# A change to a kernel

A Trainium2 kernel in Tile. Each change is traced through the code before it is run; then its result is given, and at the end why.

## The inputs

From the reference program:

~~~python
D_MODEL = 2048
BATCH = 1
SEQ = 256
DEPTH = 1
MIX_WIDTH = D_MODEL
ATTN_HEAD_DIM = 128
ATTN_WIDTH = MIX_WIDTH // 2
ATTN_HEADS = ATTN_WIDTH // ATTN_HEAD_DIM
MOBA_BLOCK = 256
MOBA_TOPK = 3
MOBA_QCHUNK = 32
REL_BUCKETS = 32
REL_MAX_DIST = 128
SSM_WIDTH = MIX_WIDTH - ATTN_WIDTH
SSM_HEAD_DIM = 64
SSM_HEADS = SSM_WIDTH // SSM_HEAD_DIM
SSM_GROUPS = 2
SSM_HEADS_PER_GROUP = SSM_HEADS // SSM_GROUPS
SSM_STATE = 128
SSM_CONV = 4
SSM_CHUNK = 128
SSM_CONV_CH = SSM_WIDTH + 2 * SSM_GROUPS * SSM_STATE
IN_COLS = 3 * ATTN_WIDTH + SSM_WIDTH + SSM_CONV_CH + SSM_HEADS
FFN_HIDDEN = 256 * (-(-8 * D_MODEL // (3 * 256)))
FFN_CONV = 3
NORM_EPS = 1e-6
NEG = -1e30
kernel_name = 'hybrid_moba_ssd_convffn'
_drawn_inputs = setup_inputs
def setup_inputs(seed: int = 0) -> dict:
    key = jax.random.key(seed)
    ks = jax.random.split(key, 18)
    f32 = jnp.float32
    def normal(k, shape, scale):
        return jax.random.normal(k, shape, f32) * scale
    def gain(k, width):
        return 1.0 + normal(k, (DEPTH, width), 0.02)
    x = normal(ks[0], (BATCH, SEQ, D_MODEL), 1.0)
    rel_bias = normal(ks[1], (REL_BUCKETS, ATTN_HEADS), 0.5)
    ln_mix_pre = gain(ks[2], D_MODEL)
    w_in = normal(ks[3], (DEPTH, D_MODEL, IN_COLS), D_MODEL ** -0.5)
    ssm_conv_w = normal(ks[4], (DEPTH, SSM_CONV, SSM_CONV_CH), SSM_CONV ** -0.5)
    ssm_conv_b = normal(ks[5], (DEPTH, SSM_CONV_CH), 0.02)
    dt0 = jnp.exp(jax.random.uniform(ks[6], (DEPTH, SSM_HEADS), f32, math.log(1e-3), math.log(1e-1)))
    dt_bias = dt0 + jnp.log(-jnp.expm1(-dt0))
    a_log = jnp.log(jax.random.uniform(ks[7], (DEPTH, SSM_HEADS), f32, 1.0, 16.0))
    d_skip = 1.0 + normal(ks[8], (DEPTH, SSM_HEADS), 0.1)
    ssm_norm_w = gain(ks[9], SSM_WIDTH)
    w_out = normal(ks[10], (DEPTH, MIX_WIDTH, D_MODEL), MIX_WIDTH ** -0.5)
    ln_mix_post = gain(ks[11], D_MODEL)
    ln_ffn_pre = gain(ks[12], D_MODEL)
    w_ffn_up = normal(ks[13], (DEPTH, D_MODEL, 2 * FFN_HIDDEN), D_MODEL ** -0.5)
    ffn_conv_w = normal(ks[14], (DEPTH, FFN_CONV, 2 * FFN_HIDDEN), FFN_CONV ** -0.5)
    ffn_conv_b = normal(ks[15], (DEPTH, 2 * FFN_HIDDEN), 0.02)
    w_ffn_down = normal(ks[16], (DEPTH, FFN_HIDDEN, D_MODEL), FFN_HIDDEN ** -0.5)
    ln_ffn_post = gain(ks[17], D_MODEL)
    return {'x': x, 'rel_bias': rel_bias, 'ln_mix_pre': ln_mix_pre, 'w_in': w_in,
            'ssm_conv_w': ssm_conv_w, 'ssm_conv_b': ssm_conv_b, 'dt_bias': dt_bias, 'a_log': a_log,
            'd_skip': d_skip, 'ssm_norm_w': ssm_norm_w, 'w_out': w_out, 'ln_mix_post': ln_mix_post,
            'ln_ffn_pre': ln_ffn_pre, 'w_ffn_up': w_ffn_up, 'ffn_conv_w': ffn_conv_w,
            'ffn_conv_b': ffn_conv_b, 'w_ffn_down': w_ffn_down, 'ln_ffn_post': ln_ffn_post}
def setup_inputs(seed=0):
    import zlib
    import numpy as np
    out = dict(_drawn_inputs(seed))
    spreads = {}
    factors = {'ssm_norm_w': 3.671,
     'ln_mix_post': 3.532,
     'ln_ffn_pre': 3.511,
     'ffn_conv_b': 3.477,
     'ln_ffn_post': 4.892}
    for name, (base, spread) in spreads.items():
        noise = np.random.default_rng([zlib.crc32(name.encode()), seed]).standard_normal(out[name].shape)
        drawn = base * np.exp(spread * noise) if base else spread * noise
        out[name] = jnp.asarray(drawn.astype(out[name].dtype))
    for name, factor in factors.items():
        out[name] = (out[name] * factor).astype(out[name].dtype)
    return out
~~~

## The kernel

This version passes the check below. Parts that the changes do not touch are left out, as marked.

~~~python
from contextlib import ExitStack
import numpy as np
import concourse.bass as bass
import concourse.tile as tile
from concourse import mybir
from concourse._compat import with_exitstack
F32 = mybir.dt.float32
F32R = mybir.dt.float32r
I32 = mybir.dt.int32
AF = mybir.ActivationFunctionType
ALU = mybir.AluOpType
AX = mybir.AxisListType
PSUM = bass.MemoryType.PSUM
DRAM = bass.MemoryType.DRAM
P = 128
D = 2048
S = 256
NT = S // P
KT = D // P
H = 8
SH = 16
SG = 2
FF = 5632
NF = FF // P
HALF = NF // 2
EPS = 1e-6
NEG = -1e30
QSCALE = 128.0 ** -0.5
UE = 1024
RELW = 384
RAWB = 4
SPLB = 4
C3 = 88 + 24
V_MIXPOST, V_FFNPRE, V_FFNPOST, V_HEADS = 0, D, 2 * D, 3 * D
def f32(ap):
    return ap.bitcast(F32)
class Weights:
    def __init__(self, nc, pool, units):
        self.nc, self.pool, self.units = nc, pool, units
# ... lines 40 to 58 left out
    def take(self):
        while not self.ready:
            self.fetch()
        return self.ready.pop(0)
@with_exitstack
def decoder_layer(ctx, tc, x, xT, win, wdt, wout, wup, wdown, relb, vec, cols, mconv, fconv,
# ... lines 65 to 67 left out
    pers = ctx.enter_context(tc.tile_pool(name="pers", bufs=1))
# ... lines 69 to 71 left out
    aux = nc.gpsimd.dma_start
    def row_bcast(off, n):
        return bass.AP(tensor=vec.tensor, offset=vec.offset + off, ap=[[0, P], [1, n]])
    def psum(name):
        return msc.tile([P, 512], F32, name=name, tag="m")
    def tok(t):
        return slice(t * P, (t + 1) * P)
    def chunk(c):
        return slice(c * 512, (c + 1) * 512)
    def mean_rsqrt(src, inv):
        w = src.shape[-1]
        a, y, q, r = (pers.tile([P, w], F32, name="rs" + n, tag=f"rs{n}{w}", bufs=4)
                      for n in "ayqr")
        nc.vector.tensor_scalar(a, src, inv, EPS, op0=ALU.mult, op1=ALU.add)
        nc.gpsimd.tensor_tensor(y, a, mhalf[:, :w], op=ALU.pow)
        nc.vector.tensor_tensor(q, y, y, op=ALU.mult)
        nc.vector.tensor_tensor(q, q, a, op=ALU.mult)
        nc.vector.tensor_scalar(q, q, -0.5, 1.5, op0=ALU.mult, op1=ALU.add)
        nc.vector.tensor_tensor(r, y, q, op=ALU.mult)
        return r
    def row_sum_rsqrt(parts, n):
        a = pers.tile([P, 1], F32, name="rsum", tag="rsum", bufs=4)
        nc.vector.tensor_reduce(a, parts, axis=AX.X, op=ALU.add)
        return mean_rsqrt(a, 1.0 / n)
    def along_tokens(dst, rs):
        ps = psum("prb")
        for t in range(NT):
            nc.tensor.transpose(ps[:, tok(t)], rs[t].to_broadcast([P, P]), ident)
        nc.scalar.copy(dst, ps[:, :S])
    def square_sum(dst, src):
        junk = pers.tile([P, 512], F32, name="junk", tag="junk", bufs=1)
        nc.scalar.activation(junk, src, AF.Square, accum_out=dst)
    def split_evac(dst, k, ts, ps):
        hi, lo = dst[0][:, k, ts], dst[1][:, k, ts]
        nc.scalar.copy(hi, ps)
        nc.vector.tensor_tensor(lo, ps, f32(hi), op=ALU.subtract)
    def split_scaled(dst, k, ts, src, w):
        hi, lo = dst[0][:, k, ts], dst[1][:, k, ts]
        nc.scalar.activation(hi, src, AF.Copy, scale=w)
        nc.vector.scalar_tensor_tensor(lo, src, w, f32(hi), op0=ALU.mult, op1=ALU.subtract)
    def cols_part(ps, w, aT, k, j):
        ah, al = aT
        s = tok(j)
# ... lines 115 to 133 stand in the diff
            for j in range(8):
# ... lines 135 to 141 stand in the diff
        return [acc.tile([P, 512], F32, name="pa", tag="a") for _ in range(NT)]
    def rows_part(ps, w, aT, k0, t, first, last):
        ah, al = aT
        for j in range(2):
            s = chunk(j)
            a, b = ah[:, k0 + j, tok(t)], al[:, k0 + j, tok(t)]
# ... lines 148 to 183 stand in the diff
    nc.scalar.activation(warm, mhalf, AF.Exp)
    rbc = pers.tile([P, S], F32, name="rbc", tag="rbc", bufs=1)
    hT = [pers.tile([P, KT, S], F32R, name=f"h{c}", tag="h", bufs=2) for c in "hl"]
    with ExitStack() as mctx:
        mx = mctx.enter_context(tc.tile_pool(name="mx", bufs=1))
        mT = [mx.tile([P, KT, S], F32R, name=f"m{c}") for c in "hl"]
        with ExitStack() as actx:
            ax = actx.enter_context(tc.tile_pool(name="ax", bufs=1))
            dr = actx.enter_context(tc.tile_pool(name="dr", bufs=1, space=DRAM))
# ... lines 193 to 199 left out
            ws.fetch()
            load_x(4, 4)
            for _ in range(3):
                ws.fetch()
            load_x(8, 8)
            hv = ax.tile([P, 3, SH], F32, name="hv")
            nc.sync.dma_start(out=hv, in_=row_bcast(V_HEADS, 48))
            wdr = ax.tile([P, KT, SH], F32, name="wdr")
# ... lines 208 to 244 stand in the diff
            aneg = ax.tile([P, SH], F32, name="aneg")
            nc.scalar.activation(aneg, hv[:, 1, :], AF.Exp)
# ... lines 247 to 302 stand in the diff
                    nc.vector.scalar_tensor_tensor(c[:, sh:], u[:, :S - sh], wv[:, 3 - sh:4 - sh],
                                                   c[:, sh:], op0=ALU.mult, op1=ALU.add)
# ... lines 305 to 435 stand in the diff
                                 stop=True)
                pm = ax.tile([P, 3 * P], F32, name="pm", tag="pm", bufs=3)
                parts = (slice(0, S), slice(S, S + P))
                nc.vector.tensor_tensor(pm[:, :S], lg[:, :S], bias[:, h, :], op=ALU.add)
                nc.vector.tensor_tensor(pm[:, S:], lg[:, S:S + P], bias[:, h, P:], op=ALU.add)
                st = ax.tile([P, 4], F32, name="st", tag="st", bufs=2)
                for i, p in enumerate(parts):
                    nc.vector.tensor_reduce(st[:, i:i + 1], pm[:, p], axis=AX.X, op=ALU.max)
                nc.vector.tensor_scalar(st[:, :2], st[:, :2], -1.0, None, op0=ALU.mult)
                for i, p in enumerate(parts):
                    nc.scalar.activation(pm[:, p], pm[:, p], AF.Exp, bias=st[:, i:i + 1],
                                         accum_out=st[:, 2 + i:3 + i])
                nc.vector.reciprocal(st[:, 2:], st[:, 2:])
# ... lines 449 to 459 stand in the diff
                split_evac(mT, h, slice(0, S), po[:, :S])
            for h in range(H):
                pq = col_psum()
                cols_tile(pq, hT)
                qT = ax.tile([P, S], F32, name="qT", tag="qk", bufs=4)
                nc.vector.scalar_tensor_tensor(qT, pq, QSCALE, rbc, op0=ALU.mult, op1=ALU.mult)
                pk = col_psum()
# ... lines 467 to 473 stand in the diff
            aux(out=xt[:, t, :], in_=x[0, tok(t), :])
        px = mctx.enter_context(tc.tile_pool(name="px", bufs=1))
        wpost = px.tile([P, D], F32, name="wpost")
        aux(out=wpost, in_=row_bcast(V_MIXPOST, D))
        lnrow = px.tile([P, D], F32, name="lnrow")
        aux(out=lnrow, in_=row_bcast(V_FFNPRE, D))
        own = [px.tile([P, 4, UE], F32R, name=f"own{c}") for c in "hl"]
        ws.place.update({C3 + i: (own[0][:, i, :], own[1][:, i, :]) for i in range(4)})
        ss = [[pers.tile([P, 4], F32, name=f"ss{n}{t}") for t in range(NT)] for n in range(3)]
        h2 = [pers.tile([P, KT, S], F32R, name=f"h2{c}", tag="h", bufs=2) for c in "hl"]
        def post(c):
            def fn(t, ps):
# ... lines 486 to 517 stand in the diff
    wpo = fp.tile([P, D], F32, name="wpo")
    aux(out=wpo, in_=row_bcast(V_FFNPOST, D))
    gT = [fp.tile([P, HALF, S], F32R, name=f"g{c}", tag=f"g{c}") for c in "hl"]
    fa = pers.tile([P, NT, D], F32, name="fa", tag="mm", bufs=1)
    rb2 = pers.tile([P, S], F32, name="rb2", tag="rbc", bufs=1)
    def conv_ffn(f, ps):
        wv = fcv[:, f, :]
        u, c = (fp.tile([P, S], F32, name="cf" + n, tag="cf", bufs=8) for n in "uc")
        nc.vector.tensor_tensor(u, ps, rb2, op=ALU.mult)
        nc.scalar.activation(c, u, AF.Identity, scale=wv[:, 2:3], bias=wv[:, 3:4])
        for sh in (1, 2):
            nc.vector.scalar_tensor_tensor(c[:, sh:], u[:, :S - sh], wv[:, 2 - sh:3 - sh],
                                           c[:, sh:], op0=ALU.mult, op1=ALU.add)
        return c
    def fdone(half, c):
        def fn(t, ps):
# ... lines 534 to 543 left out
            for q in range(4):
                cs = chunk(q)
                x1 = xt[:, t, cs]
                if q == 1:
                    nc.scalar.activation(fa[:, t, cs], fa[:, t, cs], AF.Copy, scale=r)
                    nc.gpsimd.tensor_tensor(x1, x1, fa[:, t, cs], op=ALU.add)
                else:
                    nc.vector.scalar_tensor_tensor(x1, fa[:, t, cs], r, x1, op0=ALU.mult,
# ... lines 552 to 582 stand in the diff
    return np.ascontiguousarray(a.transpose(3, 0, 2, 1, 4)).reshape(-1, P, UE)
def _rows_units(w):
    k, n = w.shape
    a = w.reshape(k // 256, 2, P, n // 512, 512)
    return np.ascontiguousarray(a.transpose(3, 0, 2, 1, 4)).reshape(n // 512, k // 256, P, UE)
def _one_hot():
    n = np.arange(256)
    nf = np.maximum(n, 1).astype(np.float32)
    large = 16 + (np.log(nf / np.float32(16)) / np.float32(np.log(8.0)) * np.float32(16)).astype(np.int32)
    bucket = np.where(n < 16, n, np.minimum(large, 31))
    oh = np.zeros((33, RELW), np.float32)
    for m in range(RELW):
        d = 255 - m
        oh[bucket[d] if d >= 0 else 32, m] = 1.0
# ... lines 597 to 607 stand in the diff
    from concourse.bass_utils import run_bass_kernel_spmd
    a = {n: np.asarray(v) for n, v in inputs.items()}
    w_in, w_out, w_up, w_down = (a[n][0] for n in ("w_in", "w_out", "w_ffn_up", "w_ffn_down"))
    def cols(w):
        return _cols_units(w)
    def rows(w):
# ... lines 614 to 632 left out
    arrays = {
        "x": a["x"],
        "xT": np.ascontiguousarray(a["x"][0].reshape(S, KT, P).transpose(2, 1, 0)),
        "win": win,
        "wdt": wdt,
        "wout": wout,
        "wup": wup,
        "wdown": wdown,
        "relb": np.concatenate([a["rel_bias"], np.full((1, H), NEG, f4)]),
# ... lines 642 to 648 stand in the diff
        "onehot": _one_hot(),
    }
    nc = bacc.Bacc("TRN2", target_bir_lowering=False, num_devices=1)
    args, feed = [], {}
    for name, arr in arrays.items():
        arr = np.ascontiguousarray(arr)
        feed[f"in_{name}_dram"] = arr
        args.append(nc.dram_tensor(f"in_{name}_dram", arr.shape, mybir.dt.from_np(arr.dtype),
                                   kind="ExternalInput").ap())
    args.append(nc.dram_tensor("out_0_dram", (1, S, D), F32, kind="ExternalOutput").ap())
# ... lines 659 to 662 left out
~~~

## The check

Each version is built for the chip and then run in the instruction-level simulator with its race detector on. The run must end, and the outputs must be finite and agree with the reference within bounds. A version can fail by a data race, a semaphore race, a deadlock, NaN or inf, wrong values, a read of memory that it has not written, or a refusal by the build. The simulator fills memory that was never written with NaN and refuses most reads of bytes that still belong to an earlier tile. Tile gives a tile its slot at its first write; tiles of one tag take their slots in the order in which the code first writes them, while other ready work may be reordered; a deadlock over slots is found when the kernel is built.

## Change 1, to the kernel above

~~~diff
--- before.py
+++ after.py
@@ -115,19 +115,30 @@
         nc.tensor.matmul(ps, w[0][:, s], ah[:, k, :], start=(k == 0), stop=False)
         nc.tensor.matmul(ps, w[0][:, s], al[:, k, :], start=False, stop=False)
         nc.tensor.matmul(ps, w[1][:, s], ah[:, k, :], start=False, stop=(k == KT - 1))
+    pending = []
+    def defer(units, fn, *args):
+        pending.append([units, fn, args])
+    def tick():
+        ws.fetch()
+        for p in pending:
+            p[0] -= 1
+        due = [p for p in pending if p[0] <= 0]
+        pending[:] = [p for p in pending if p[0] > 0]
+        for _, fn, args in due:
+            fn(*args)
     def cols_tile(ps, aT):
         for u in range(2):
             w = ws.take()
             for j in range(8):
                 cols_part(ps, w, aT, u * 8 + j, j)
-            ws.fetch()
+            tick()
     def cols_group(pss, aT):
         for u in range(2):
             for ps in pss:
                 w = ws.take()
                 for j in range(8):
                     cols_part(ps, w, aT, u * 8 + j, j)
-                ws.fetch()
+                tick()
     def cols_pair(pss, aT):
         for u in range(2):
             w = [ws.take() for _ in pss]
@@ -135,7 +146,7 @@
                 for i, ps in enumerate(pss):
                     cols_part(ps, w[i], aT, u * 8 + j, j)
             for _ in pss:
-                ws.fetch()
+                tick()
     def col_psum():
         return acc.tile([P, 512], F32, name="pa", tag="a")[:, :S]
     def chunk_psums():
@@ -148,36 +159,44 @@
             nc.tensor.matmul(ps, a, w[0][:, s], start=(first and j == 0), stop=False)
             nc.tensor.matmul(ps, a, w[1][:, s], start=False, stop=False)
             nc.tensor.matmul(ps, b, w[0][:, s], start=False, stop=(last and j == 1))
-    def rows_chunk(pss, aT, kts, first=True, last=True, stagger=0, done=None):
+    def rows_chunk(pss, aT, kts, first=True, last=True, done=None):
         n = len(kts)
-        for i in range(n - stagger):
+        for i in range(n):
             w = ws.take()
             for t in range(NT):
                 rows_part(pss[t], w, aT, kts[i], t, first and i == 0, last and i == n - 1)
-            ws.fetch()
-        tail = [ws.take() for _ in range(stagger)]
-        for t in range(NT):
-            half = stagger // 2
-            order = list(range(stagger)) if t == 0 else (list(range(half, stagger))
-                                                         + list(range(half)))
+            tick()
+        if done:
+            for t in range(NT):
+                done(t, pss[t])
+    def rows_staggered(pss, aT, kts, done, late):
+        n = len(kts) - 8
+        for i in range(n):
+            w = ws.take()
+            for t in range(NT):
+                rows_part(pss[t], w, aT, kts[i], t, i == 0, False)
+            tick()
+        tail = [ws.take() for _ in range(8)]
+        for t, order in ((0, range(8)), (1, (4, 5, 6, 7, 0, 1, 2, 3))):
             for o, j in enumerate(order):
-                i = n - stagger + j
-                rows_part(pss[t], tail[j], aT, kts[i], t, first and n == stagger and o == 0,
-                          last and o == stagger - 1)
-                if t == NT - 1 and j >= half:
-                    ws.fetch()
-            if done:
-                done(t, pss[t])
+                rows_part(pss[t], tail[j], aT, kts[n + j], t, n == 0 and o == 0, o == 7)
+                if t == 1:
+                    if j >= 4:
+                        tick()
+                    if o == late[0]:
+                        late[1]()
+            done(t, pss[t])
     ws = Weights(nc, wp, [win[i] for i in range(win.shape[0])]
                  + [wout[i] for i in range(wout.shape[0])]
                  + [w for half in range(2)
                     for w in [wup[half * 88 + i] for i in range(88)]
                     + [wdown[half * 44 + i] for i in range(44)]])
-    cst = pers.tile([P, 4, P], F32, name="cst")
-    ident, flip, tri, negm = (cst[:, i, :] for i in range(4))
+    cstt = pers.tile([P, 4 * P + SH], F32, name="cst")
+    ident, flip, tri, negm = (cstt[:, i * P:(i + 1) * P] for i in range(4))
+    fold = cstt[:2 * SH, 4 * P:]
     ones = tri[:, P - 1:P]
-    cw = pers.tile([P, 24], F32, name="cw")
-    lnm, nw = cw[:, :KT], cw[:, KT:]
+    cw = pers.tile([P, 40], F32, name="cw")
+    lnm, lnf, nw = cw[:, :KT], cw[:, KT:2 * KT], cw[:, 2 * KT:]
     mhalf = pers.tile([P, 2], F32, name="mhalf")
     nc.vector.memset(mhalf, -0.5)
     warm = pers.tile([P, 2], F32, name="warm")
@@ -208,37 +227,37 @@
             nc.sync.dma_start(out=wdr, in_=wdt)
             mch = ax.tile([P, 12, 5], F32, name="mch")
             nc.sync.dma_start(out=mch, in_=mconv)
-            nc.sync.dma_start(out=cst, in_=consts)
+            nc.sync.dma_start(out=cstt, in_=consts)
             rb = ax.tile([33, H], F32, name="rb")
             aux(out=rb, in_=relb)
-            oh = ax.tile([33, RELW], F32, name="oh", tag="t4", bufs=1)
+            oh = ax.tile([33, RELW], F32, name="oh")
             aux(out=oh, in_=onehot)
-            xs = [ax.tile([P, 1024], F32, name=f"xs{t}") for t in range(NT)]
-            xsq = [xs[i].rearrange("p (k c) -> p k c", c=S) for i in range(2)]
             pab = [psum("pab")[:, :S] for _ in range(2)] + [col_psum() for _ in range(2)]
             cols_group(pab, hT)
-            sq = [ax.tile([P, 4, S], F32, name="sq", tag="acsb", bufs=2) for _ in range(2)]
+            wd = ax.tile([P, KT, 2 * SH], F32R, name="wd")
+            nc.scalar.copy(wd[:, :, :SH], wdr)
+            nc.vector.tensor_tensor(wd[:, :, SH:], wdr, f32(wd[:, :, :SH]), op=ALU.subtract)
+            pd = psum("pd")[:2 * SH, :S]
+            for k in range(KT):
+                nc.tensor.matmul(pd, wd[:, k, :], hT[0][:, k, :], start=(k == 0), stop=False)
+                nc.tensor.matmul(pd, wd[:, k, :], hT[1][:, k, :], start=False,
+                                 stop=(k == KT - 1))
+            dsb = ax.tile([2 * SH, S], F32, name="dsb")
+            nc.scalar.copy(dsb, pd)
+            sq = pers.tile([P, 4, 4, S], F32, name="sq", tag="xt", bufs=1)
             for g in range(4):
                 xg = xr[:, g * 4:g * 4 + 4, :]
-                if g < 2:
-                    nc.gpsimd.tensor_tensor(sq[g], xg, xg, op=ALU.mult)
-                else:
-                    nc.gpsimd.tensor_tensor(xsq[g - 2], xg, xg, op=ALU.mult)
-                if g > 0:
-                    s_g = sq[1] if g == 1 else xsq[g - 2]
-                    nc.vector.tensor_tensor(sq[0], sq[0], s_g, op=ALU.add)
-            nc.vector.tensor_tensor(sq[0][:, :2], sq[0][:, :2], sq[0][:, 2:], op=ALU.add)
-            nc.vector.tensor_tensor(sq[0][:, 0], sq[0][:, 0], sq[0][:, 1], op=ALU.add)
-            ms = ax.tile([P, NT], F32, name="ms")
+                nc.gpsimd.tensor_tensor(sq[:, g], xg, xg, op=ALU.mult)
+            for g in range(1, 4):
+                nc.vector.tensor_tensor(sq[:, 0], sq[:, 0], sq[:, g], op=ALU.add)
+            s0 = sq[:, 0]
+            nc.vector.tensor_tensor(s0[:, :2], s0[:, :2], s0[:, 2:], op=ALU.add)
+            nc.vector.tensor_tensor(s0[:, 0], s0[:, 0], s0[:, 1], op=ALU.add)
+            pms = psum("pms")
             for t in range(NT):
-                pms = psum("pms")
-                nc.tensor.matmul(pms[:, :1], sq[0][:, 0, tok(t)], ones, start=True, stop=True)
-                nc.vector.tensor_copy(ms[:, t:t + 1], pms[:, :1])
-            rr = mean_rsqrt(ms, 1.0 / D)
+                nc.tensor.matmul(pms[:, t:t + 1], s0[:, 0, tok(t)], ones, start=True, stop=True)
+            rr = mean_rsqrt(pms[:, :NT], 1.0 / D)
             along_tokens(rbc, [rr[:, t:t + 1] for t in range(NT)])
-            wd = ax.tile([P, KT, 2, SH], F32R, name="wd")
-            nc.scalar.copy(wd[:, :, 0, :], wdr)
-            nc.vector.tensor_tensor(wd[:, :, 1, :], wdr, f32(wd[:, :, 0, :]), op=ALU.subtract)
             rh = ax.tile([P, NT], F32, name="rh")
             nc.vector.tensor_scalar(rh, rr, 0.5, None, op0=ALU.mult)
             nc.vector.tensor_scalar(mch, mch, 0.5, None, op0=ALU.mult)
@@ -247,56 +266,58 @@
             nc.vector.tensor_scalar(aneg, aneg, -1.0, None, op0=ALU.mult)
             def small(name):
                 return ax.tile([P, NT, SH], F32, name=name)
-            pd = [psum("pd").rearrange("p (i c) -> p i c", c=SH) for _ in range(NT)]
-            dxr = small("dxr")
-            for t in range(NT):
-                for k in range(KT):
-                    nc.tensor.matmul(pd[t][:, :2, :], hT[0][:, k, tok(t)], wd[:, k],
-                                     start=(k == 0), stop=False)
-                    nc.tensor.matmul(pd[t][:, 0, :], hT[1][:, k, tok(t)], wd[:, k, 0, :],
-                                     start=False, stop=(k == KT - 1))
-            for t in range(NT):
-                nc.scalar.activation(dxr[:, t, :], pd[t][:, 1, :], AF.Copy)
-                nc.vector.tensor_tensor(dxr[:, t, :], dxr[:, t, :], pd[t][:, 0, :], op=ALU.add)
-                nc.vector.scalar_tensor_tensor(dxr[:, t, :], dxr[:, t, :], rr[:, t:t + 1],
-                                               hv[:, 0, :], op0=ALU.mult, op1=ALU.add)
-            e, s1, s2, q1, dts, adt = (small(n) for n in ("de", "ds", "dss", "dq", "dts", "adt"))
-            nc.vector.scalar_tensor_tensor(e, dxr, -1.0, dxr, op0=ALU.mult, op1=ALU.min)
-            nc.scalar.activation(e, e, AF.Exp)
-            nc.vector.tensor_scalar(s1, e, 2.0, None, op0=ALU.add)
-            nc.vector.reciprocal(s1, s1)
-            nc.vector.tensor_tensor(s1, s1, e, op=ALU.mult)
-            nc.vector.tensor_tensor(s2, s1, s1, op=ALU.mult)
-            nc.vector.tensor_scalar(q1, s2, 2.0 / 17, 2.0 / 15, op0=ALU.mult, op1=ALU.add)
-            for c in (13, 11, 9, 7, 5, 3, 1):
-                nc.vector.tensor_tensor(q1, q1, s2, op=ALU.mult)
-                nc.vector.tensor_scalar(q1, q1, 2.0 / c, None, op0=ALU.add)
-            nc.vector.tensor_tensor(q1, q1, s1, op=ALU.mult)
-            nc.vector.scalar_tensor_tensor(dts, dxr, 0.0, q1, op0=ALU.max, op1=ALU.add)
-            nc.vector.tensor_tensor(adt, dts, aneg[:, None, :].to_broadcast([P, NT, SH]),
-                                    op=ALU.mult)
-            acs, nacs = small("acs"), small("nacs")
+            dts, adt, acs, nacs = (small(n) for n in ("dts", "adt", "acs", "nacs"))
             dec, eacs = (ax.tile([P, SH], F32, name=n) for n in ("dec", "eacs"))
-            pc = psum("pc").rearrange("p (t c) -> p t c", t=4)
-            for t in range(NT):
-                nc.tensor.matmul(pc[:, t, :SH], tri, adt[:, t, :], start=True, stop=True)
-            nc.tensor.matmul(pc[:, 2, :SH], ones.to_broadcast([P, P]), adt[:, 0, :], start=True,
-                             stop=True)
-            nc.vector.tensor_copy(acs, pc[:, :NT, :SH])
-            nc.vector.tensor_scalar(nacs, acs, -1.0, None, op0=ALU.mult)
-            nc.vector.tensor_tensor(dec, pc[:, 2, :SH], acs[:, 0, :], op=ALU.subtract)
-            nc.scalar.activation(dec, dec, AF.Exp)
-            nc.scalar.activation(eacs, acs[:, 1, :], AF.Exp)
-            pat = psum("pat")
-            for t in range(NT):
-                nc.tensor.transpose(pat[:SH, tok(t)], acs[:, t, :], ident)
-            acr = ax.tile([SH, S], F32, name="acr")
-            nc.vector.tensor_copy(acr, pat[:SH, :S])
+            rows = pers.tile([P, NT, SG, 8, P], F32, name="rows", tag="mm", bufs=1)
             acd = dr.tile([SH, S], F32, name="acd")
-            aux(out=acd, in_=acr)
+            def time_steps():
+                e, s1, s2, q1, dxr = (small(n) for n in ("de", "ds", "dss", "dq", "dxr"))
+                pdt = psum("pdt").rearrange("p (i c) -> p i c", c=SH)
+                for t in range(NT):
+                    nc.tensor.matmul(pdt[:, t, :], dsb[:, tok(t)], fold, start=True, stop=True)
+                for t in range(NT):
+                    nc.vector.scalar_tensor_tensor(dxr[:, t, :], pdt[:, t, :], rr[:, t:t + 1],
+                                                   hv[:, 0, :], op0=ALU.mult, op1=ALU.add)
+                nc.vector.scalar_tensor_tensor(e, dxr, -1.0, dxr, op0=ALU.mult, op1=ALU.min)
+                nc.scalar.activation(e, e, AF.Exp)
+                nc.vector.tensor_scalar(s1, e, 2.0, None, op0=ALU.add)
+                nc.vector.reciprocal(s1, s1)
+                nc.vector.tensor_tensor(s1, s1, e, op=ALU.mult)
+                nc.vector.tensor_tensor(s2, s1, s1, op=ALU.mult)
+                nc.vector.tensor_scalar(q1, s2, 2.0 / 17, 2.0 / 15, op0=ALU.mult, op1=ALU.add)
+                for c in (13, 11, 9, 7, 5, 3, 1):
+                    nc.vector.tensor_tensor(q1, q1, s2, op=ALU.mult)
+                    nc.vector.tensor_scalar(q1, q1, 2.0 / c, None, op0=ALU.add)
+                nc.vector.tensor_tensor(q1, q1, s1, op=ALU.mult)
+                nc.vector.scalar_tensor_tensor(dts, dxr, 0.0, q1, op0=ALU.max, op1=ALU.add)
+                nc.vector.tensor_tensor(adt, dts, aneg[:, None, :].to_broadcast([P, NT, SH]),
+                                        op=ALU.mult)
+            def decays():
+                pc = psum("pc").rearrange("p (i c) -> p i c", c=SH)
+                for t in range(NT):
+                    nc.tensor.matmul(pc[:, t, :], tri, adt[:, t, :], start=True, stop=True)
+                nc.tensor.matmul(pc[:, 2, :], ones.to_broadcast([P, P]), adt[:, 0, :], start=True,
+                                 stop=True)
+                nc.vector.tensor_copy(acs, pc[:, :NT, :])
+                nc.vector.tensor_scalar(nacs, acs, -1.0, None, op0=ALU.mult)
+                nc.vector.tensor_tensor(dec, pc[:, 2, :], acs[:, 0, :], op=ALU.subtract)
+                nc.scalar.activation(dec, dec, AF.Exp)
+                nc.scalar.activation(eacs, acs[:, 1, :], AF.Exp)
+            def decay_rows():
+                pat = psum("pat")
+                for t in range(NT):
+                    nc.tensor.transpose(pat[:SH, tok(t)], acs[:, t, :], ident)
+                acr = ax.tile([SH, S], F32, name="acr")
+                nc.vector.tensor_copy(acr, pat[:SH, :S])
+                aux(out=acd, in_=acr)
+                for g in range(SG):
+                    for t in range(NT):
+                        aux(out=rows[:, t, g],
+                            in_=bass.AP(tensor=acd.tensor, offset=acd.offset + g * 8 * S + t * P,
+                                        ap=[[0, P], [S, 8], [1, P]]))
             def conv_mix(f, ps, dst):
                 wv = mch[:, f, :]
-                u, c, th = (ax.tile([P, S], F32, name="cm" + n, tag="cv", bufs=5) for n in "uct")
+                u, c, th = (ax.tile([P, S], F32, name="cm" + n, tag="cv", bufs=6) for n in "uct")
                 nc.vector.tensor_tensor(u, ps, rbc, op=ALU.mult)
                 nc.scalar.activation(c, u, AF.Identity, scale=wv[:, 3:4], bias=wv[:, 4:5])
                 for sh in (1, 2, 3):
@@ -305,131 +326,150 @@
                 nc.scalar.activation(th, c, AF.Tanh)
                 nc.vector.scalar_tensor_tensor(dst, th, 1.0, c, op0=ALU.add, op1=ALU.mult)
             bc = ax.tile([P, 4, S], F32, name="bc")
+            xs = [ax.tile([P, 1024], F32, name=f"xs{t}") for t in range(NT)]
             btok = ax.tile([P, SG, P], F32, name="btok")
             cbT = ax.tile([P, NT, SG, P], F32, name="cbT")
-            for f in (8, 9, 10, 11, 0, 1, 2, 3, 4, 5, 6, 7):
-                if f >= 8:
-                    pa = pab[f - 8]
-                else:
-                    pa = col_psum()
-                    cols_tile(pa, hT)
-                if f >= 8:
-                    conv_mix(f, pa, bc[:, f - 8, :])
-                else:
-                    xsT = ax.tile([P, S], F32, name="xsT", tag="cv", bufs=5)
-                    conv_mix(f, pa, xsT)
-                    px = psum("px")
-                    for t in range(NT):
-                        nc.tensor.transpose(px[:, tok(t)], xsT[:, tok(t)], ident)
-                    for t in range(NT):
-                        nc.scalar.copy(xs[t][:, tok(f)], px[:, tok(t)])
-                if f == 9:
-                    pbt = psum("pbt").rearrange("p (g c) -> p g c", c=P)
+            def b_and_c():
+                pbt = psum("pbt").rearrange("p (g c) -> p g c", c=P)
+                for g in range(SG):
+                    nc.tensor.transpose(pbt[:, g, :], bc[:, g, :P], ident)
+                nc.scalar.copy(btok, pbt[:, :SG, :])
+                pcb = psum("pcb").rearrange("p (t g c) -> p t g c", t=NT, g=SG)
+                for t in range(NT):
                     for g in range(SG):
-                        nc.tensor.transpose(pbt[:, g, :], bc[:, g, :P], ident)
-                    nc.scalar.copy(btok, pbt[:, :SG, :])
-                if f == 11:
-                    pcb = psum("pcb").rearrange("p (t g c) -> p t g c", t=NT, g=SG)
-                    for t in range(NT):
-                        for g in range(SG):
-                            nc.tensor.matmul(pcb[:, t, g, :], bc[:, g, tok(t)],
-                                             bc[:, 2 + g, tok(t)], start=True, stop=True)
-                    nc.scalar.copy(cbT, pcb)
+                        nc.tensor.matmul(pcb[:, t, g, :], bc[:, g, tok(t)],
+                                         bc[:, 2 + g, tok(t)], start=True, stop=True)
+                nc.scalar.copy(cbT, pcb)
+            def x_tokens(f, xsT):
+                px = psum("px")
+                for t in range(NT):
+                    nc.tensor.transpose(px[:, tok(t)], xsT[:, tok(t)], ident)
+                for t in range(NT):
+                    nc.scalar.copy(xs[t][:, tok(f)], px[:, tok(t)])
+            def bias_rows():
+                pr = psum("pr")
+                nc.tensor.matmul(pr[:H, :RELW], rb, oh, start=True, stop=True)
+                rv = ax.tile([H, RELW], F32, name="rv")
+                nc.vector.tensor_copy(rv, pr[:H, :RELW])
+                rd = dr.tile([H, RELW], F32, name="rd")
+                aux(out=rd, in_=rv)
+                hank = bv[:, 1, :].rearrange("p (h c) -> p h c", h=H)
+                aux(out=hank, in_=bass.AP(tensor=rd.tensor, offset=rd.offset,
+                                          ap=[[1, P], [RELW, H], [1, S]]))
+                return hank
+            def bias_table(hank, i):
+                pb = psum("pb").rearrange("p (h c) -> p h c", h=2)
+                nc.tensor.matmul(pb, flip, hank[:, 2 * i:2 * i + 2, :], start=True, stop=True)
+                nc.scalar.copy(bias[:, 2 * i:2 * i + 2, :], pb)
             bv = pers.tile([P, 2, D], F32, name="bv", tag="xt", bufs=1)
             bias = bv[:, 0, :].rearrange("p (h c) -> p h c", h=H)
             v = bv[:, 1, :].rearrange("p (t c) -> p t c", t=NT)
-            pr = psum("pr")
-            nc.tensor.matmul(pr[:H, :RELW], rb, oh, start=True, stop=True)
-            rv = ax.tile([H, RELW], F32, name="rv", tag="t4", bufs=1)
-            nc.vector.tensor_copy(rv, pr[:H, :RELW])
-            rd = dr.tile([H, RELW], F32, name="rd")
-            aux(out=rd, in_=rv)
-            for hh in range(2):
-                hank = ax.tile([P, 4, S], F32, name="hank", tag="acsb", bufs=2)
-                aux(out=hank, in_=bass.AP(tensor=rd.tensor, offset=rd.offset + hh * 4 * RELW,
-                                          ap=[[1, P], [RELW, 4], [1, S]]))
-                for i in range(2):
-                    pb = psum("pb").rearrange("p (h c) -> p h c", h=2)
-                    nc.tensor.matmul(pb, flip, hank[:, 2 * i:2 * i + 2, :], start=True, stop=True)
-                    h0 = hh * 4 + i * 2
-                    nc.scalar.copy(bias[:, h0:h0 + 2, :], pb)
-            def per_head(ap, n):
-                return ap[:, :, None].to_broadcast([P, n, 64])
+            def per_head(ap):
+                return ap[:, :, None].to_broadcast([P, 8, 64])
             def heads(ap):
                 return ap.rearrange("p (h d) -> p h d", d=64)
             prev = ax.tile([P, SG, 512], F32, name="prev")
-            def ssd(t, g):
-                hs = slice(g * 8, g * 8 + 8)
-                xg = xs[t][:, chunk(g)]
-                row = ax.tile([P, 8, P], F32, name="row", tag="acsb", bufs=2)
-                aux(out=row, in_=bass.AP(tensor=acd.tensor, offset=acd.offset + g * 8 * S + t * P,
-                                         ap=[[0, P], [S, 8], [1, P]]))
-                xc = ax.tile([P, 512], F32, name="xc", tag="xc", bufs=2)
-                nc.gpsimd.tensor_tensor(heads(xc), heads(xg), per_head(dts[:, t, hs], 8),
-                                        op=ALU.mult)
-                nc.gpsimd.tensor_tensor(heads(xg), heads(xg), per_head(hv[:, 2, hs], 8),
-                                        op=ALU.mult)
-                mts = []
+            xcs = {}
+            def ssd_decay(t, g):
                 for b in range(2):
-                    seg = row[:, b * 4:b * 4 + 4, :]
+                    seg = rows[:, t, g, b * 4:b * 4 + 4, :]
                     for i in range(4):
                         h = g * 8 + b * 4 + i
-                        nc.vector.scalar_tensor_tensor(seg[:, i, :], seg[:, i, :],
+                        nc.gpsimd.scalar_tensor_tensor(seg[:, i, :], seg[:, i, :],
                                                        nacs[:, t, h:h + 1], negm,
                                                        op0=ALU.add, op1=ALU.add)
                     nc.scalar.activation(seg, seg, AF.Exp)
                     nc.gpsimd.tensor_tensor(seg, seg,
                                             cbT[:, t, g, :][:, None, :].to_broadcast([P, 4, P]),
                                             op=ALU.mult)
-                    mts.append(seg)
+            def ssd_inputs(t, g):
+                hs = slice(g * 8, g * 8 + 8)
+                xg = xs[t][:, chunk(g)]
+                xc = ax.tile([P, 512], F32, name="xc", tag="xc", bufs=4)
+                nc.gpsimd.tensor_tensor(heads(xc), heads(xg), per_head(dts[:, t, hs]), op=ALU.mult)
+                nc.gpsimd.tensor_tensor(heads(xg), heads(xg), per_head(hv[:, 2, hs]), op=ALU.mult)
+                xcs[t, g] = xc
+                if t == 0:
+                    xd = ax.tile([P, 512], F32, name="xd", tag="xc", bufs=4)
+                    nc.gpsimd.tensor_tensor(heads(xd), heads(xc), per_head(dec[:, hs]),
+                                            op=ALU.mult)
+                    xcs[g] = xd
+            def ssd_diag(t, g):
+                xg = xs[t][:, chunk(g)]
                 py = psum("py")
                 for i in range(8):
-                    nc.tensor.matmul(py[:, i * 64:(i + 1) * 64], mts[i // 4][:, i % 4, :],
-                                     xc[:, i * 64:(i + 1) * 64], start=True, stop=True)
+                    nc.tensor.matmul(py[:, i * 64:(i + 1) * 64], rows[:, t, g, i, :],
+                                     xcs[t, g][:, i * 64:(i + 1) * 64], start=True, stop=True)
                 nc.vector.tensor_tensor(xg, xg, py, op=ALU.add)
                 if t == 0:
-                    nc.gpsimd.tensor_tensor(heads(xc), heads(xc), per_head(dec[:, hs], 8),
-                                            op=ALU.mult)
                     pst = psum("pst")
-                    nc.tensor.matmul(pst, btok[:, g, :], xc, start=True, stop=True)
+                    nc.tensor.matmul(pst, btok[:, g, :], xcs[g], start=True, stop=True)
                     nc.scalar.copy(prev[:, g, :], pst)
-                else:
-                    po = psum("po")
-                    nc.tensor.matmul(po, bc[:, 2 + g, tok(1)], prev[:, g, :], start=True,
-                                     stop=True)
-                    yo = ax.tile([P, 512], F32, name="yo", tag="xc", bufs=2)
-                    nc.vector.tensor_tensor(heads(yo), heads(po), per_head(eacs[:, hs], 8),
-                                            op=ALU.mult)
-                    nc.vector.tensor_tensor(xg, xg, yo, op=ALU.add)
+            def ssd_off(g):
+                xg = xs[1][:, chunk(g)]
+                po = psum("po")
+                nc.tensor.matmul(po, bc[:, 2 + g, tok(1)], prev[:, g, :], start=True, stop=True)
+                yo = ax.tile([P, 512], F32, name="yo", tag="xc", bufs=4)
+                nc.vector.tensor_tensor(heads(yo), heads(po),
+                                        per_head(eacs[:, g * 8:g * 8 + 8]), op=ALU.mult)
+                nc.vector.tensor_tensor(xg, xg, yo, op=ALU.add)
+            for i in range(4):
+                conv_mix(8 + i, pab[i], bc[:, i, :])
+            hk = []
+            defer(2, time_steps)
+            defer(4, b_and_c)
+            defer(5, decays)
+            defer(6, lambda: hk.append(bias_rows()))
+            defer(7, decay_rows)
+            for i in range(4):
+                defer(11 + i, lambda i=i: bias_table(hk[0], i))
+            for i, (t, g) in enumerate(((0, 0), (1, 0), (0, 1), (1, 1))):
+                defer(9 + 2 * i, ssd_decay, t, g)
             for g in range(SG):
                 for t in range(NT):
-                    ssd(t, g)
+                    defer(9 + 8 * g, ssd_inputs, t, g)
+                defer(14 + 6 * g, ssd_diag, 0, g)
+                defer(15 + 6 * g, ssd_diag, 1, g)
+                defer(16 + 6 * g, ssd_off, g)
+            for f in range(8):
+                pa = col_psum()
+                cols_tile(pa, hT)
+                xsT = ax.tile([P, S], F32, name="xsT", tag="cv", bufs=6)
+                conv_mix(f, pa, xsT)
+                pending.insert(0, [1, x_tokens, (f, xsT)])
+            def gate(c):
+                def fn(t, ps):
+                    sz = ax.tile([P, 512], F32, name="sz", tag="sz", bufs=4)
+                    nc.scalar.activation(sz, ps, AF.Tanh, scale=rh[:, t:t + 1])
+                    nc.vector.scalar_tensor_tensor(sz, sz, 1.0, ps, op0=ALU.add, op1=ALU.mult)
+                    gate_norm(c, t, sz)
+                return fn
+            def gate_norm(c, t, sz):
+                y = xs[t][:, chunk(c)]
+                nc.vector.scalar_tensor_tensor(y, sz, rh[:, t:t + 1], y, op0=ALU.mult,
+                                               op1=ALU.mult)
+                sg = ax.tile([P, 1], F32, name="sg", tag="sg", bufs=2)
+                square_sum(sg, y)
+                rg = mean_rsqrt(sg, 1.0 / 512)
+                nc.vector.tensor_scalar(y, y, rg, None, op0=ALU.mult)
+                defer(3, gate_out, c, t)
+            def gate_out(c, t):
+                y = xs[t][:, chunk(c)]
+                pt = psum("pyt").rearrange("p (j c) -> p j c", c=P)
+                for j in range(4):
+                    nc.tensor.transpose(pt[:, j, :], y[:, tok(j)], ident)
+                for j in range(4):
+                    k = c * 4 + j
+                    split_scaled(mT, 8 + k, tok(t), pt[:, j, :], nw[:, k:k + 1])
             for c in range(2):
-                pss = chunk_psums()
-                rows_chunk(pss, hT, range(0, KT, 2))
-                for t in range(NT):
-                    y = xs[t][:, chunk(c)]
-                    sz = ax.tile([P, 512], F32, name="sz", tag="sz", bufs=2)
-                    nc.scalar.activation(sz, pss[t], AF.Tanh, scale=rh[:, t:t + 1])
-                    nc.vector.scalar_tensor_tensor(sz, sz, 1.0, pss[t], op0=ALU.add, op1=ALU.mult)
-                    nc.vector.scalar_tensor_tensor(y, sz, rh[:, t:t + 1], y, op0=ALU.mult,
-                                                   op1=ALU.mult)
-                    sg = ax.tile([P, 1], F32, name="sg", tag="sg", bufs=2)
-                    square_sum(sg, y)
-                    rg = mean_rsqrt(sg, 1.0 / 512)
-                    nc.vector.tensor_scalar(y, y, rg, None, op0=ALU.mult)
-                    pt = psum("pyt").rearrange("p (j c) -> p j c", c=P)
-                    for j in range(4):
-                        nc.tensor.transpose(pt[:, j, :], y[:, tok(j)], ident)
-                    for j in range(4):
-                        k = c * 4 + j
-                        split_scaled(mT, 8 + k, tok(t), pt[:, j, :], nw[:, k:k + 1])
+                rows_chunk(chunk_psums(), hT, range(0, KT, 2), done=gate(c))
+            def v_out(c):
+                def fn(t, ps):
+                    nc.scalar.activation(v[:, t, chunk(c)], ps, AF.Copy, scale=rr[:, t:t + 1])
+                return fn
             for c in range(2):
-                pss = chunk_psums()
-                rows_chunk(pss, hT, range(0, KT, 2))
-                for t in range(NT):
-                    nc.scalar.activation(v[:, t, chunk(c)], pss[t], AF.Copy, scale=rr[:, t:t + 1])
-            def attention(h, qT, kT):
+                rows_chunk(chunk_psums(), hT, range(0, KT, 2), done=v_out(c))
+            def logits(h, qT, kT):
                 lg = psum("lg")
                 nc.tensor.matmul(lg[:, :S], qT[:, tok(1)], kT, start=True, stop=True)
                 nc.tensor.matmul(lg[:, S:S + P], qT[:, tok(0)], kT[:, tok(0)], start=True,
@@ -449,11 +489,15 @@
                 for i, p in enumerate(parts):
                     nc.vector.tensor_scalar(pm[:, p], pm[:, p], st[:, 2 + i:3 + i], None,
                                             op0=ALU.mult)
+                defer(2, transposed, h, pm)
+            def transposed(h, pm):
                 pt = psum("ppt")
                 for j, i in enumerate((2, 0, 1)):
                     nc.tensor.transpose(pt[:, tok(j)], pm[:, tok(i)], ident)
                 pT = ax.tile([P, 3 * P], F32, name="pT", tag="pm", bufs=3)
                 nc.scalar.copy(pT, pt[:, :3 * P])
+                defer(1, values, h, pT)
+            def values(h, pT):
                 po = psum("pav")
                 nc.tensor.matmul(po[:, :S], v[:, 0, tok(h)], pT[:, :S], start=True, stop=False)
                 nc.tensor.matmul(po[:, P:S], v[:, 1, tok(h)], pT[:, S:], start=False, stop=True)
@@ -467,7 +511,12 @@
                 cols_tile(pk, hT)
                 kT = ax.tile([P, S], F32, name="kT", tag="qk", bufs=4)
                 nc.vector.tensor_tensor(kT, pk, rbc, op=ALU.mult)
-                attention(h, qT, kT)
+                defer(1, logits, h, qT, kT)
+            lo, hi = range(8, KT, 2), range(0, 8, 2)
+            first = [chunk_psums() for _ in range(2)]
+            for c in range(2):
+                rows_chunk(first[c], mT, lo, last=False)
+            assert not pending
         mm = pers.tile([P, NT, D], F32, name="mm", tag="mm", bufs=1)
         xt = pers.tile([P, NT, D], F32, name="xt", tag="xt", bufs=1)
         for t in range(NT):
@@ -486,32 +535,43 @@
                 square_sum(ss[0][t][:, c:c + 1], ps)
                 nc.vector.tensor_tensor(mm[:, t, chunk(c)], ps, wpost[:, chunk(c)], op=ALU.mult)
             return fn
-        r2 = []
+        r2, hls = [], {}
         def last_post(t, ps):
-            post(3)(t, ps)
+            square_sum(ss[0][t][:, 3:4], ps)
             r = row_sum_rsqrt(ss[0][t], D)
+            nc.vector.tensor_tensor(mm[:, t, chunk(3)], ps, wpost[:, chunk(3)], op=ALU.mult)
             for q in range(4):
                 x1 = xt[:, t, chunk(q)]
                 nc.vector.scalar_tensor_tensor(x1, mm[:, t, chunk(q)], r, x1, op0=ALU.mult,
                                                op1=ALU.add)
-                hl = px.tile([P, 512], F32, name="hl", tag="hl", bufs=2)
-                nc.gpsimd.tensor_tensor(hl, x1, lnrow[:, chunk(q)], op=ALU.mult)
+                if not direct(t, q):
+                    hl = px.tile([P, 512], F32, name="hl", tag="hl", bufs=4)
+                    nc.gpsimd.tensor_tensor(hl, x1, lnrow[:, chunk(q)], op=ALU.mult)
+                    hls[t, q] = hl
+            if t == 1:
+                to_features(1)
+        def direct(t, q):
+            return t == 1 and q == 0
+        def to_features(t):
+            for q in range(4):
+                src = xt[:, t, chunk(q)] if direct(t, q) else hls[t, q]
                 pt = psum("pxt").rearrange("p (j c) -> p j c", c=P)
                 for j in range(4):
-                    nc.tensor.transpose(pt[:, j, :], hl[:, tok(j)], ident)
-                split_evac(h2, slice(q * 4, q * 4 + 4), tok(t), pt)
+                    nc.tensor.transpose(pt[:, j, :], src[:, tok(j)], ident)
+                if direct(t, q):
+                    for j in range(4):
+                        k = q * 4 + j
+                        split_scaled(h2, k, tok(t), pt[:, j, :], lnf[:, k:k + 1])
+                else:
+                    split_evac(h2, slice(q * 4, q * 4 + 4), tok(t), pt)
             for q in range(4):
                 square_sum(ss[1][t][:, q:q + 1], xt[:, t, chunk(q)])
             r2.append(row_sum_rsqrt(ss[1][t], D))
-        lo, hi = range(8, KT, 2), range(0, 8, 2)
-        first = [chunk_psums() for _ in range(2)]
-        for c in range(2):
-            rows_chunk(first[c], mT, lo, last=False)
         for c in range(2):
             rows_chunk(first[c], mT, hi, first=False, done=post(c))
         both = list(lo) + list(hi)
         rows_chunk(chunk_psums(), mT, both, done=post(2))
-        rows_chunk(chunk_psums(), mT, both, stagger=8, done=last_post)
+        rows_staggered(chunk_psums(), mT, both, last_post, (5, lambda: to_features(0)))
     fp = ctx.enter_context(tc.tile_pool(name="fp", bufs=1))
     fcv = fp.tile([P, 2 * NF, 4], F32, name="fcv")
     aux(out=fcv, in_=fconv)
@@ -552,31 +612,35 @@
                                                    op1=ALU.add)
                 (nc.sync if q % 2 else nc.scalar).dma_start(out=out[0, tok(t), cs], in_=x1)
         return fn
+    def gated(i, pg, pu):
+        cg = conv_ffn(i, pg)
+        nc.scalar.activation(cg, cg, AF.Gelu_apprx_tanh)
+        cu = conv_ffn(NF + i, pu)
+        k = i % HALF
+        nc.vector.tensor_tensor(cu, cg, cu, op=ALU.mult)
+        nc.scalar.copy(gT[0][:, k, :], cu)
+        nc.vector.tensor_tensor(gT[1][:, k, :], cu, f32(gT[0][:, k, :]), op=ALU.subtract)
     for half in range(2):
-        for i in range(HALF):
-            f = half * HALF + i
+        for i in range(half * HALF, (half + 1) * HALF):
             pg, pu = col_psum(), col_psum()
-            if f == 0:
+            if i == 0:
                 cols_pair([pg, pu], h2)
-                along_tokens(rb2, r2)
+                defer(2, along_tokens, rb2, r2)
+                defer(2, gated, i, pg, pu)
             else:
                 cols_tile(pg, h2)
-            cg = conv_ffn(f, pg)
-            nc.scalar.activation(cg, cg, AF.Gelu_apprx_tanh)
-            if f > 0:
                 cols_tile(pu, h2)
-            cu = conv_ffn(NF + f, pu)
-            nc.vector.tensor_tensor(cu, cg, cu, op=ALU.mult)
-            nc.scalar.copy(gT[0][:, i, :], cu)
-            nc.vector.tensor_tensor(gT[1][:, i, :], cu, f32(gT[0][:, i, :]), op=ALU.subtract)
+                gated(i, pg, pu)
         if half == 1:
             own = [pers.tile([P, 4, UE], F32R, name=f"end{c}", tag="h", bufs=2) for c in "hl"]
             n = len(ws.units) - 8
             ws.place.update({n + i: (own[0][:, i, :], own[1][:, i, :]) for i in range(4)})
         for c in range(4):
-            last = half == 1 and c == 3
-            rows_chunk(chunk_psums(), gT, range(0, HALF, 2), stagger=(8 if last else 0),
-                       done=fdone(half, c))
+            if half == 1 and c == 3:
+                rows_staggered(chunk_psums(), gT, range(0, HALF, 2), fdone(1, 3),
+                               (-1, None))
+            else:
+                rows_chunk(chunk_psums(), gT, range(0, HALF, 2), done=fdone(half, c))
 def _cols_units(w):
     k, n = w.shape
     a = w.reshape(k // 1024, 8, P, n // P, P)
@@ -597,11 +661,13 @@
     return oh
 def _constants():
     i = np.arange(P)
-    c = np.zeros((P, 4, P), np.float32)
-    c[i, 0, i] = 1.0
-    c[i, 1, P - 1 - i] = 1.0
-    c[:, 2, :] = i[:, None] <= i[None, :]
-    c[:, 3, :] = np.where(i[:, None] <= i[None, :], 0.0, NEG)
+    c = np.zeros((P, 4 * P + SH), np.float32)
+    c[i, i] = 1.0
+    c[i, 2 * P - 1 - i] = 1.0
+    c[:, 2 * P:3 * P] = i[:, None] <= i[None, :]
+    c[:, 3 * P:4 * P] = np.where(i[:, None] <= i[None, :], 0.0, NEG)
+    j = np.arange(2 * SH)
+    c[j, 4 * P + j % SH] = 1.0
     return c
 def kernel(**inputs):
     import concourse.bacc as bacc
@@ -642,7 +708,7 @@
         "vec": np.concatenate([a[n].reshape(-1) for n in
                                ("ln_mix_post", "ln_ffn_pre", "ln_ffn_post", "dt_bias", "a_log", "d_skip")]),
         "cols": np.concatenate([a[n].reshape(-1, P).T for n in
-                                ("ln_mix_pre", "ssm_norm_w")], axis=1),
+                                ("ln_mix_pre", "ln_ffn_pre", "ssm_norm_w")], axis=1),
         "mconv": taps(a["ssm_conv_w"], a["ssm_conv_b"]),
         "fconv": taps(a["ffn_conv_w"], a["ffn_conv_b"]),
         "consts": _constants(),
~~~

### Trace

1. Hunks in order.
 - `pending`, `defer`, `tick` replace bare `ws.fetch()` calls.
 - `rows_staggered` splits off from `rows_chunk` and gains `late`.
 - `cst` becomes `cstt` [P, 528] with `fold`; `cw` grows to 40 columns with `lnf`.
 - `oh` loses tag `t4`. `wd` and `pd` move ahead of the norm, and `dsb` is added there. `sq` moves to pers tag `xt`, and `pms` becomes one bank.
 - Time steps, decays and rows become deferred functions. `rows` sits in pers tag `mm`, and `cv` goes 5 to 6.
 - Bias goes through `hank` inside `bv`. SSD splits into five parts, with `xc` 2 to 4.
 - The gate uses `done`, with `sz` 2 to 4. Attention is split in three. The first `wout` chunks move inside `ax`.
 - `last_post`/`to_features` use `hl` 2 to 4, and `direct` uses `lnf`.
 - The FFN defers `along_tokens` and `gated`. Host constants and `cols` are reshaped.

2. Does the defer clock run producers before consumers? `tick` decrements all entries, takes the due ones in list order, then runs them; entries added meanwhile wait for the next tick. Tile f ends at tick 2f+2. `time_steps` runs at tick 2, `b_and_c` at 4, `decays` at 5, `bias_rows` at 6, `decay_rows` at 7. `x_tokens(3)` is due at tick 9, as is `ssd_inputs(t, 0)`, and `pending.insert(0, ...)` puts the transposes first. At tick 17, `x_tokens(7)` precedes `ssd_inputs(t, 1)`. Diagonals run at 14, 15, 20, 21 and off-diagonals at 16, 22. Gate chunk 0 finishes after tick 24 and chunk 1 after tick 32, so `xs` is complete before each. Order holds.

3. Does `xc` with four slots deadlock? Tick 9 writes xc(0,0), xd(0), xc(1,0); tick 16 writes `yo`, the fourth. Tick 17 needs three slots, and `ssd_diag` at 14 and 15 has read the first three. No cycle. `cv`: `xsT` of tile f is read by `x_tokens` one tick into tile f+1, before that tile's `conv_mix`. Six slots suffice.

4. The last head: `logits` at +1, `transposed` two ticks later, `values` one later, four ticks in all. The two `rows_chunk(first[c], mT, lo, last=False)` calls give 4 + 4 = 8 ticks, so `assert not pending` holds. They read mT tiles 8 to 15, written by `gate_out` three ticks after each gate. Tiles 0 to 7 are read only later, in the `hi` pass and the passes over `both`, after `values`.

5. Weight indices: 8 + 16 + 16 + 16 + 32 = 88 units of `win`, then 8 + 8 + 8 = 24 before the last chunk, so C3 = 112 still names it. `ws.place.update` now comes after eight `wout` takes, near unit 96 plus the prefetch lead; four early fetches are printed. That is short of 112 for a small lead. The body of `fetch` is left out.

6. `rows_staggered`: with kts of 8, n = 0, the first matmul has `n == 0 and o == 0`, the last `o == 7`. At t = 1, o = 5, `to_features(0)` runs after `done(0, ...)` filled `hls[0, q]`. `r2` gets token tile 0, then 1. Four `hl` tiles of t = 0 are all read before `last_post(1)` writes three more. The direct tile multiplies by `lnf`, host columns 16 to 31 of `cols`, in the order lnm, lnf, nw. With 11 entries n = 3, and `late[0] == -1` never fires.

7. Does the fold give the right dt product? `pd` holds hi-weight rows 0 to 15 and lo-weight rows 16 to 31, and `fold` has ones at (j, j % 16). The sum is (wh + wl)·(hh + hl). `pdt` and `pms` use finished single matmuls on disjoint columns of a bank. A later start clears bits and not data, as the Trainium skill's PSUM page states, so earlier columns survive.

8. Tag `xt`: `sq`, `bv`, `xt`, each 16384 bytes. `bv` is first written by the hank DMA at tick 6, after the `pms` matmuls read `sq`. `v` overwrites hank after tick 32, and `bias_table` reads end at tick 14. `rows` is read last at tick 21, before `mm`. Were `xr` itself under tag `xt`, writing `sq` from it would cycle; its allocation is left out, so nothing is claimed.

9. New engine use: `nc.gpsimd.scalar_tensor_tensor(seg...)` has all operands in SBUF (`rows`, `nacs`, `negm`), so the no-PSUM rule is met. Whether the builder takes this op on GpSimd the Trainium skill does not say. `mean_rsqrt(pms[:, :NT], ...)` reads PSUM once on VectorE, and the GpSimd pow reads `a` in SBUF.

10. Does `ax` still fit? Growth in bytes: `oh`/`rv` unshared +1536, `dsb` +1024, `cv` +1024, `xc` +4096, `sz` +4096, `acsb` −8192, `ms` −8. Net +3576, so the total is formed.
 - ax, raw sizes: hv 192, wdr 1024, mch 240, rb 32, oh 1536, wd 2048, dsb 1024, rh 8, aneg 64, nine smalls 1152, dec/eacs 128, acr 1024, cv 6144, bc 4096, xs 8192, btok 1024, cbT 2048, rv 1536, prev 4096, xc 8192, sz 8192, sg 8, qk 4096, pm 4608, st 32. Sum 60736.
 - mx: 32768.
 - pers: h 32768, xt 16384, mm 16384, cst 2112, cw 160, mhalf/warm 16, rbc 1024, junk 2048, rs tags 192, rsum 16, ss 96. Sum 71200.
 - wp: its tile lines are left out. `RAWB = 4`, `SPLB = 4` and units of 4096 bytes suggest 4 raw plus 4 (hi, lo) pairs = 49152. The staggered tail holds eight units, four in `own`, which needs exactly four split pairs.

11. Total 60736 + 32768 + 71200 + 49152 = 213856. The Trainium skill's SBUF page gives 224 KiB less 16 KiB of descriptor scratch, about 208 KiB = 212992. The excess is 864 bytes, and rounding small tiles to 32 bytes takes it to about 2 KiB. The same sum for the passing version gives about 210150 raw and about 211400 rounded, both under the limit, so the model does not contradict it. All these pools are open together: `ax` is nested in `mx`, with `pers` and `wp` outside.

12. The later phase: px is 8192 + 8192 + 32768 + 8192 = 57344, smaller than ax. That gives 210464 raw, which fits. fp is about 63 KiB without mx, so it also fits.

13. FFN: `defer(2, along_tokens, rb2, r2)` and `defer(2, gated, ...)` run in that order after tile 1's first column tile. At most three `a` tiles are live then, against four held by `first`. `rb2` exists before `gated` reads it.

14. Weighing: ordering, slots, weight indices and values all close. What remains is the space sum of step 11, over the limit by 1 to 2 KiB with the wp share inferred, and the unconfirmed GpSimd op of step 9. Both would be met at the build, ahead of any run. The forecast is a refusal for space while `ax` is laid out. The doubt lies in the unprinted wp lines and the approximate limit.

Verdict before the run: the build refuses it (chance of passing: 42 in 100).

### Result

The version was refused by the build.

~~~text
ValueError: I-937: Engine Pool is invalid for TensorScalarPtr instruction. Must be DVE. A scalar_tensor_tensor runs only on the Vector engine (DVE), and the compiler refuses the program. Use nc.vector.scalar_tensor_tensor
  line 436, in decoder_layer: cols_tile(pa, hT)
  line 134, in cols_tile: tick()
  line 128, in tick: fn(*args)
  line 378, in ssd_decay: nc.gpsimd.scalar_tensor_tensor(seg[:, i, :], seg[:, i, :],
~~~

## Trying a fix

Step 9 left this op open. I-937 refuses `nc.gpsimd.scalar_tensor_tensor(seg[:, i, :], ...)` in `ssd_decay`, first reached through `tick`: it must be on DVE. Change 1 moved it from `nc.vector`. A repair supplies that engine again; it is the only printed `scalar_tensor_tensor` on Pool.

~~~diff
--- before.py
+++ after.py
@@ -376,5 +376,5 @@
                     for i in range(4):
                         h = g * 8 + b * 4 + i
-                        nc.gpsimd.scalar_tensor_tensor(seg[:, i, :], seg[:, i, :],
+                        nc.vector.scalar_tensor_tensor(seg[:, i, :], seg[:, i, :],
                                                        nacs[:, t, h:h + 1], negm,
                                                        op0=ALU.add, op1=ALU.add)
~~~

The patched call has the engine that the passing version used, with the same operands and arithmetic, all in SBUF, so I-937 should go. It adds no tile and no slot. The remaining risk is what the early refusal hid: the space total of step 11, about 1 to 2 KiB over an approximate limit with the `wp` share inferred, or an order cycle among deferred functions. The margin is uncertain enough to leave passing somewhat likelier than not. Chance of passing: 62 in 100.

The patched version was refused by the build.

~~~text
ValueError: Not enough space for pool "ax" with 59.4375 kb per partition, max_allocated=0 in MemoryType.SB. There was 57.25 kb per partition left
  Pool allocated at kernel.py:210
  line 726, in kernel: decoder_layer(tc, *args)
~~~

### A second try, on top of the first

I-937 is gone; the build now stops at a fault it hid. The message gives `ax` 59.4375 kb, 60864 bytes, against 57.25 kb, 58624 bytes, left: 2240 too many. Step 10's raw 60736 plus 128 for rounding small tiles to 32 bytes (`mch`, `rh`, `sg`, `st`) gives that size. Change 1 took `oh` and `rv` off their shared slot `t4` (1536 bytes more), added `dsb` (1024), and grew `cv`, `xc` and `sz`. A repair must free 2240 bytes and leave the deferred schedule alone. `rv` is copied from the product that reads `oh`; `acr` descends from the two matmuls that read `dsb`. Each pair can share one slot without a new wait cycle, saving 1536 + 1024 = 2560, while the deeper `cv`, `xc` and `sz` rotations stay.

~~~diff
--- before.py
+++ after.py
@@ -231,5 +231,5 @@
             rb = ax.tile([33, H], F32, name="rb")
             aux(out=rb, in_=relb)
-            oh = ax.tile([33, RELW], F32, name="oh")
+            oh = ax.tile([33, RELW], F32, name="oh", tag="t4", bufs=1)
             aux(out=oh, in_=onehot)
             pab = [psum("pab")[:, :S] for _ in range(2)] + [col_psum() for _ in range(2)]
@@ -243,5 +243,5 @@
                 nc.tensor.matmul(pd, wd[:, k, :], hT[1][:, k, :], start=False,
                                  stop=(k == KT - 1))
-            dsb = ax.tile([2 * SH, S], F32, name="dsb")
+            dsb = ax.tile([2 * SH, S], F32, name="dsb", tag="dsac", bufs=1)
             nc.scalar.copy(dsb, pd)
             sq = pers.tile([P, 4, 4, S], F32, name="sq", tag="xt", bufs=1)
@@ -308,5 +308,5 @@
                 for t in range(NT):
                     nc.tensor.transpose(pat[:SH, tok(t)], acs[:, t, :], ident)
-                acr = ax.tile([SH, S], F32, name="acr")
+                acr = ax.tile([SH, S], F32, name="acr", tag="dsac", bufs=1)
                 nc.vector.tensor_copy(acr, pat[:SH, :S])
                 aux(out=acd, in_=acr)
@@ -350,5 +350,5 @@
                 pr = psum("pr")
                 nc.tensor.matmul(pr[:H, :RELW], rb, oh, start=True, stop=True)
-                rv = ax.tile([H, RELW], F32, name="rv")
+                rv = ax.tile([H, RELW], F32, name="rv", tag="t4", bufs=1)
                 nc.vector.tensor_copy(rv, pr[:H, :RELW])
                 rd = dr.tile([H, RELW], F32, name="rd")
~~~

`ax` falls to 58304 bytes, 320 under the 58624 left. The later `px` needs 57344 in the same place and fits. Both shared slots are written first by the tile whose readers feed the second one, at ticks 2 and 7 for `dsb` and `acr`, so no wait cycle arises. What remains is the slot of `xr`, whose lines are left out, under the new `sq` and `rows`, and races the simulator has not yet had a chance to see. Chance of passing: 76 in 100.

The patched version passed the check.

The run confirms both cures for the check: with the op on VectorE and two slots shared, the build accepts the kernel and the run passes, though not on a chip. It gives up the move of those adds to Pool; `acr` takes over the slot of `dsb`, whose readers it already had to follow by its data. Four `sz` slots were another place to save. "at ticks 2 and 7 for `dsb` and `acr`" is false of `dsb`: it is written before any deferred tick and read at tick 2.

## Why change 1 failed

Two rules decide the case, and both come from the build's messages. A `scalar_tensor_tensor` is accepted only on the Vector engine, whatever memory its operands are in; before the change `ssd` issued it as `nc.vector`. That error is raised while the instruction is issued, so it hid the second.

A pool has to fit whole in what the pools open with it leave per partition, and each tag in it counts its largest tile times its `bufs`. Before the change, `oh` and `rv` shared one slot, and `cv`, `xc` and `sz` had fewer slots. The removal of `acsb` gave back 8192 bytes, which did not pay for the growth.

On a chip. The build refuses this version, so no program exists and nothing reaches a chip.

The trace in hindsight. The verdict of a refusal was right, but its forecast named the fault that came second. Step 14 led with "the space sum of step 11"; the first refusal was the call that step 9 had named and left open.

The space doubt was sound too. Step 10's sum for `ax` is 128 bytes short of the builder's size, and the overrun was 2240 bytes, a little more than step 14's "1 to 2 KiB". Step 11's 213856 still rests on left-out `wp` lines.

Step 1, "SSD splits into five parts": there are four, `ssd_decay`, `ssd_inputs`, `ssd_diag`, `ssd_off`. Step 12, "fp is about 63 KiB": its printed tiles sum to 62848 bytes, about 61.4 KiB.

To carry over. When a change moves an instruction from `nc.vector` to `nc.gpsimd`, check that the builder accepts that instruction on that engine, separately from where its operands live; `scalar_tensor_tensor` is accepted only on the Vector engine. Keep a space sum that is over the limit as a second fault, since an earlier refusal can hide it.
